# A change to a kernel

A Trainium2 kernel in raw Bass. Each change is traced through the code before it is run; then its result is given, and at the end why.

## The inputs

From the reference program:

~~~python
D_MODEL = 1024
BATCH = 1
SEQ = 256
DEPTH = 1
HEAD_DIM = 64
N_NSA_HEADS = 8
N_NSA_KV = 2
NSA_REP = N_NSA_HEADS // N_NSA_KV
N_FOX_HEADS = 4
N_SB_HEADS = 4
D_NSA = N_NSA_HEADS * HEAD_DIM
D_FOX = N_FOX_HEADS * HEAD_DIM
D_SB = N_SB_HEADS * HEAD_DIM
D_MIX = D_NSA + D_FOX + D_SB
N_NSA_BRANCH = 3
CMP_LEN = 32
CMP_STRIDE = 16
CMP_HIDDEN = 128
SEL_LEN = 64
SEL_TOPK = 16
WINDOW = 512
Q_BLOCK = 128
N_EXPERTS = 32
TOP_K = 4
D_EXPERT = D_MODEL
SWIGLU_LIMIT = 7.0
SWIGLU_ALPHA = 1.702
MOE_BLOCK = 256
DEEPNORM_ALPHA = (2 * DEPTH) ** 0.25
DEEPNORM_BETA = (8 * DEPTH) ** -0.25
LN_EPS = 1e-5
RMS_EPS = 1e-6
NEG_INF = -1e30
FORGET_BIAS_INIT = 3.0
COL_NSA_Q = D_NSA
COL_NSA_KV = N_NSA_BRANCH * 2 * N_NSA_KV * HEAD_DIM
COL_NSA_GATE = N_NSA_BRANCH * N_NSA_HEADS
COL_FOX_QKV = 3 * D_FOX
COL_FOX_F = N_FOX_HEADS
COL_SB_QKV = 3 * D_SB
OFF_NSA_KV = COL_NSA_Q
OFF_NSA_GATE = OFF_NSA_KV + COL_NSA_KV
OFF_FOX_QKV = OFF_NSA_GATE + COL_NSA_GATE
F32 = jnp.float32
~~~

The reference program's inputs, by name, type and shape:

~~~text
x: float32 [1, 256, 1024]
w_in: float32 [1, 1024, 2844]
b_in: float32 [1, 2844]
cmp_pos_k: float32 [1, 32, 64]
cmp_pos_v: float32 [1, 32, 64]
cmp_w1_k: float32 [1, 2048, 128]
cmp_w2_k: float32 [1, 128, 64]
cmp_w1_v: float32 [1, 2048, 128]
cmp_w2_v: float32 [1, 128, 64]
g_out: float32 [1, 1024]
w_out: float32 [1, 1024, 1024]
ln1_g: float32 [1, 1024]
ln1_b: float32 [1, 1024]
router_w: float32 [1, 1024, 32]
router_b: float32 [1, 32]
w_gate_up: float32 [1, 32, 1024, 2048]
b_gate_up: float32 [1, 32, 2048]
w_down: float32 [1, 32, 1024, 1024]
b_down: float32 [1, 32, 1024]
ln2_g: float32 [1, 1024]
ln2_b: float32 [1, 1024]
~~~

## The kernel

This version passes the check below. Parts that the changes do not touch are left out, as marked.

~~~python
from contextlib import ExitStack
import concourse.bass as bass
from concourse import mybir
ALU = mybir.AluOpType
ACT = mybir.ActivationFunctionType
AX = mybir.AxisListType
F32 = mybir.dt.float32
BF16 = mybir.dt.bfloat16
U32 = mybir.dt.uint32
I32 = mybir.dt.int32
P = 128
TOKENS = 256
TB = TOKENS // P
D = 1024
KT = D // P
DH = 64
# ... lines 17 to 27 left out
SCALE = DH ** -0.5
LN_EPS, RMS_EPS = 1e-5, 1e-6
LIMIT, SWIGLU_ALPHA = 7.0, 1.702
MASKED = -1e30
NOT_ROUTED = -4096.0
N_ROWS, G_OUT_COL = 57, 49
GELU_C = 0.7978845608028654
# ... lines 35 to 41 stand in the diff
                 router_w, router_b, w_gu, b_gu, w_dn, b_dn, ln2_g, ln2_b, out):
    with ExitStack() as ctx:
        def sb(name, cols, dt=F32):
            return ctx.enter_context(nc.sbuf_tensor(name, [P, cols], dt))
        def sem(name):
            return ctx.enter_context(nc.semaphore(name))
        GU = KT * 2 * D
        WB = sb("WB", 2 * GU + KT * D)
# ... lines 50 to 56 stand in the diff
            def take(cols, **shape):
                a = region[:, at[0]:at[0] + cols]
                at[0] += cols
                if shape:
# ... lines 61 to 64 left out
        X = sb("X", TB * D)
        x_sb = X[:, :].rearrange("p (b d) -> p b d", b=TB)
        S1 = sb("S1", KT * TOKENS)
        oT = S1[:, :].rearrange("p (k t) -> p k t", k=KT)
        bgu = S1[:, :]
        S2 = sb("S2", 6656)
        take = carver(S2[:, :])
        x1T = take(KT * TOKENS, k=KT, t=TOKENS)
        xT = x1T
# ... lines 74 to 86 left out
        actT = take(512, c=4, s=P)
# ... lines 88 to 121 left out
        before = take(2 * P)
# ... lines 123 to 141 left out
        le_ones = take(256)
# ... lines 143 to 153 left out
        VCZ = take(512, h=8, d=DH)
# ... lines 155 to 157 left out
        take = carver(S2[:, 5888:])
# ... lines 159 to 165 left out
        take = carver(reg_a[:, 0:GU // 2])
        fbias = take(4 * 384, h=4, k=384)
        strict_add = take(768)
        strict_01 = take(768)
# ... lines 170 to 176 stand in the diff
        cols = take(N_ROWS)
        posT = cols[:, 0:32]
        mx = [take(4) for _ in range(3)]
        nmx = [take(4) for _ in range(3)]
# ... lines 181 to 184 left out
        lf = take(TB * 4, b=TB, h=4)
        lt = take(TB * 4, b=TB, h=4)
        ncq = take(TB * 4, b=TB, h=4)
        cmx = take(16)
# ... lines 189 to 215 stand in the diff
        by_act = {"kc", "vc", "ks", "kw", "fk0", "fk1", "bk0", "bk1"}
        ready, n_dve, n_act = {}, 0, 0
        for o in outputs:
            if o in by_act:
                n_act += 1
                ready[o] = ("ev_act", n_act)
            else:
                n_dve += 1
                ready[o] = ("ev_dve", n_dve)
        units = [(b, r) for r in range(4) for b in ("sel", "win")] + [("fox", 0), ("fox", 1)]
        NU = len(units)
        NSA = 8
# ... lines 228 to 234 left out
        def need(eng, what):
            n, v = ready[what]
            eng.wait_ge(s[n], v)
        def chain(eng, name):
            n = [0]
            def link(ins):
                n[0] += 1
                ins.then_inc(s[name], 1)
                eng.wait_ge(s[name], n[0])
            return link
        @block.sync
        def _(sp_):
            sp = sp_
            sp.dma_start(x_sb, x[0].rearrange("(b p) d -> p b d", p=P)).then_inc(s["x_in"], 16)
            w_v = w_in[0].rearrange("(k p) n -> p k n", p=P)
            for dst, src in ((rows[0:16, :], pos_k[0].rearrange("(j a) d -> j (a d)", a=2)),
                             (rows[16:32, :], pos_v[0].rearrange("(j a) d -> j (a d)", a=2)),
                             (rows[32:37, :], b_in[0, C_KC:C_KC + 5 * P].rearrange("(r n) -> r n", n=P)),
                             (rows[37:41, :].rearrange("r (g d) -> r g d", g=2),
                              b_in[0, 0:C_KC].rearrange("(g r d) -> r g d", g=2, r=4)),
                             (rows[41:45, :], b_in[0, C_FQ:C_FQ + 4 * P].rearrange("(r n) -> r n", n=P)),
                             (rows[45:49, :], b_in[0, C_BQ:C_BQ + 4 * P].rearrange("(r n) -> r n", n=P)),
                             (rows[49:53, :].rearrange("r (g d) -> r g d", g=2),
                              g_out[0, 0:512].rearrange("(g r d) -> r g d", g=2, r=4)),
# ... lines 259 to 276 stand in the diff
                kk = KT // GU_CHUNKS
                src = gu_v[2 * i + par] if isinstance(i, int) else gu_v[bass.ds(2 * i + par, 1)].rearrange("e p k n -> (e p) k n")
                sp.dma_start(gu_slot[par][:, kk * c:kk * c + kk, :], src[:, kk * c:kk * c + kk, :]).then_inc(s_gul[par][c], 16)
            def load_dn(i, par, c):
                kk = KT // DN_CHUNKS
                src = dn_v[2 * i + par] if isinstance(i, int) else dn_v[bass.ds(2 * i + par, 1)].rearrange("e p k n -> (e p) k n")
                sp.dma_start(dn_slot[:, kk * c:kk * c + kk, :], src[:, kk * c:kk * c + kk, :]).then_inc(s_dnl[par][c], 16)
            def count_extra_blocks(e):
                n = sp.value_load(nx[0:1, e:e + 1] if isinstance(e, int) else nx[0:1, bass.ds(e, 1)], min_val=0, max_val=MAX_EXTRA)
# ... lines 286 to 299 stand in the diff
            sp.wait_ge(s["ssqm"], 6)
            xcount = sp.alloc_register("sp_extra_blocks")
            sp.reg_mov(xcount, 0)
            for c in (0, 1):
                load_gu(0, 0, c)
            for c in range(1, GU_CHUNKS):
                load_gu(0, 1, c)
# ... lines 307 to 309 left out
            sp.wait_ge(s["routed"], 1)
            with sp.Fori(0, PAIRS - 1) as i:
                for par in range(2):
                    count_extra_blocks(2 * i + par)
                    for c in range(GU_CHUNKS):
                        xc = use_by_extra_blocks(c)
                        sp.wait_ge(s["guc"], i * (2 * GU_CHUNKS) + (par * GU_CHUNKS + c + 1))
                        sp.wait_ge(s["xguc"], xc)
                        load_gu(i + 1, par, c)
                    for c in range(DN_CHUNKS):
                        xc = use_by_extra_blocks(c)
                        sp.wait_ge(s["dn_used"], i * (2 * DN_CHUNKS) + (par * DN_CHUNKS + c + 1))
                        sp.wait_ge(s["xdnc"], xc)
                        load_dn(i + par, 1 - par, c)
            count_extra_blocks(N_EXPERTS - 2)
            for c in range(DN_CHUNKS):
                xc = use_by_extra_blocks(c)
                sp.wait_ge(s["dn_used"], (N_EXPERTS - 2) * DN_CHUNKS + c + 1)
                sp.wait_ge(s["xdnc"], xc)
                load_dn(PAIRS - 1, 1, c)
            sp.wait_ge(s["guc"], (N_EXPERTS - 1) * GU_CHUNKS)
            sp.wait_ge(s["xguc"], use_by_extra_blocks(GU_CHUNKS - 1))
            for t, src in ((fg, ln2_g), (fb, ln2_b)):
                sp.dma_start(t, src[0:1, :].broadcast_to([P, D])).then_inc(s["ln2_ld"], 16)
            for b in range(TB):
                sp.wait_ge(s["fout"], b + 1)
                sp.dma_start(out[0, P * b:P * b + P, :], yf[:, b, :]).then_inc(s["outd"], 16)
            sp.wait_ge(s["outd"], 16 * TB)
        @block.gpsimd
        def _(pool):
# ... lines 340 to 347 left out
            sel_op(out=causal[:, P:384], in_=causal[:, P:384], compare_op=ALU.is_ge, fill=MASKED, base=P,
                   pattern=[[-1, 256]], channel_multiplier=1).then_inc(s["tables"], 1)
            pool.iota(dist[:, 0:P], [[1, P]], base=0, channel_multiplier=-1,
                      allow_small_or_imprecise_dtypes=True).then_inc(s["tables"], 1)
            pool.iota(dist[:, P:384], [[1, 256]], base=-P, channel_multiplier=-1,
                      allow_small_or_imprecise_dtypes=True).then_inc(s["tables"], 1)
            for t in (kzs, kzw, fkz, bqz, kv2[0], kv2[1]):
                pool.memset(t, 0.0).then_inc(s["zer"], 1)
            link(pool.memset(le_ones, -1.0))
            sel_op(out=le_ones[:, 0:P], in_=le_ones[:, 0:P], compare_op=ALU.is_ge, fill=0.0, base=0,
                   pattern=[[1, P]], channel_multiplier=-1).then_inc(s["tables"], 1)
            link(pool.memset(neg_ge, -1.0))
            sel_op(out=neg_ge, in_=neg_ge, compare_op=ALU.is_ge, fill=0.0, base=0,
                   pattern=[[-1, P]], channel_multiplier=1).then_inc(s["tables"], 1)
            pool.iota(iota_s, [[1, SLOTS]], base=0, channel_multiplier=0,
                      allow_small_or_imprecise_dtypes=True).then_inc(s["tables"], 1)
            link(pool.iota(pidx, [[0, SLOTS]], base=0, channel_multiplier=1, allow_small_or_imprecise_dtypes=True))
            pool.tensor_scalar(pidx[32:64, :], pidx[32:64, :], -32.0, None, ALU.add).then_inc(s["tables"], 1)
            pool.wait_ge(s["tables"], 7)
            link(pool.memset(avail, 1.0))
            sel_op(out=avail[:, 0:1], in_=avail[:, 0:1], compare_op=ALU.is_ge, fill=0.0, base=-(CMP_LEN - 1),
                   pattern=[[0, 1]], channel_multiplier=1).then_inc(s["tables"], 1)
            pool.memset(half, -0.5).then_inc(s["tables"], 1)
            pool.memset(ones1, 1.0).then_inc(s["tables"], 1)
            link(pool.memset(before, 1.0))
            sel_op(out=before[:, 0:P], in_=before[:, 0:P], compare_op=ALU.is_ge, fill=0.0, base=-1,
                   pattern=[[1, P]], channel_multiplier=-1).then_inc(s["tables"], 1)
            pool.iota(dc, [[-P, TB], [CMP_STRIDE, 16]], base=CMP_LEN - 1, channel_multiplier=-1,
                      allow_small_or_imprecise_dtypes=True).then_inc(s["masks"], 1)
            link(pool.memset(vmask, 1.0))
            link(sel_op(out=vmask, in_=vmask, compare_op=ALU.is_ge, fill=0.0, base=0, pattern=[[-16, 8]],
                        channel_multiplier=1))
            sel_op(out=vmask, in_=vmask, compare_op=ALU.is_ge, fill=0.0, base=15, pattern=[[16, 8]],
                   channel_multiplier=-1).then_inc(s["masks"], 1)
            pool.memset(kcz, 0.0).then_inc(s["masks"], 1)
# ... lines 383 to 389 stand in the diff
                            pattern=[[0, 2], [1, 256]], channel_multiplier=-1))
                sel_op(out=t[:, 512:768], in_=t[:, 512:768], compare_op=ALU.is_ge, fill=fill, base=-1,
                       pattern=[[0, 2], [1, P]], channel_multiplier=-1).then_inc(s["masks"], 1)
            pool.wait_ge(s["ttr"], NSA)
            pool.tensor_scalar(y, x_sb, ALPHA, None, ALU.mult).then_inc(s["xa"], 1)
            for j in range(2):
                pool.wait_ge(s["zcp"], j + 1)
                if j == 0:
                    pool.wait_ge(s["masks"], 6)
                pool.tensor_tensor(zm[j], zc[j], strict_add, ALU.add).then_inc(s["zmk"], 1)
            for g in range(3):
                pool.wait_ge(s["rms_in"], g + 1)
                pool.tensor_tensor(rms[:, 2 * g:2 * g + 2], rms[:, 2 * g:2 * g + 2], half[:, 0:2], ALU.pow)\
                    .then_inc(s["rms_p"], 1)
            for b in range(TB):
                pool.wait_ge(s["lnstat"], b + 1)
                pool.tensor_tensor(st[:, 24 + 4 * b + 2:24 + 4 * b + 3], st[:, 24 + 4 * b + 1:24 + 4 * b + 2],
                                   half[:, 0:1], ALU.pow).then_inc(s["lnp"], 1)
            for b in range(TB):
                pool.wait_ge(s["fin"], b + 1)
                pool.tensor_tensor(st[:, 24 + 4 * b + 2:24 + 4 * b + 3], st[:, 24 + 4 * b + 1:24 + 4 * b + 2],
                                   half[:, 0:1], ALU.pow).then_inc(s["flnp"], 1)
        @block.scalar
        def _(act):
            link = chain(act, "a_self")
            for dst, src in ((w2sb[:, 0:DH], w2_k[0]), (w2sb[:, DH:2 * DH], w2_v[0]),
                             (rb, router_b[0:1, :].broadcast_to([P, N_EXPERTS]))):
                act.dma_start(dst, src).then_inc(s["smalls"], 16)
            for b in (1, 3):
                act.wait_ge(s["xt_ps"], b + 1)
                act.activation(xT[:, 2 * b:2 * b + 2, :].rearrange("p k t -> p (k t)"), PB[b][:, :], ACT.Copy)\
                   .then_inc(s["xt_sb"], 1)
            act.wait_ge(s["kvp_ok"], 1)
            act.wait_ge(s["zer"], 6)
            def bias_copy(dst, src, name, p0, p1):
                return act.activation(dst, src, ACT.Identity, bias=cols[p0:p1, bcol[name]:bcol[name] + 1])
            def evict(n):
                name = outputs[n]
# ... lines 428 to 434 stand in the diff
                    bias_copy(d[64:128, 1, 0:255], ps[64:128, 1:256], name, 64, 128)
                    bias_copy(d[64:128, 0, 0:255], ps[0:64, 1:256], name, 0, 64)
                    bias_copy(d[0:64, 1, 0:256], ps[64:128, 0:256], name, 64, 128).then_inc(s["ev_act"], 1)
                elif name in ("bk0", "bk1"):
                    bias_copy(bk[:, int(name[-1]), :], ps[:, 0:256], name, 0, 128).then_inc(s["ev_act"], 1)
                else:
                    d = {"ks": kzs, "kw": kzw, "fk0": fkz[:, 0], "fk1": fkz[:, 1]}[name]
                    bias_copy(d[0:64, 0, :], ps[0:64, 0:256], name, 0, 64)
                    bias_copy(d[64:128, 1, :], ps[64:128, 0:256], name, 64, 128).then_inc(s["ev_act"], 1)
            for n in range(len(early)):
                evict(n)
            act.wait_ge(s["hid_dve"], 1)
            act.activation(hu[0:64, :], hu[0:64, :], ACT.Tanh).then_inc(s["hid_act"], 1)
            act.wait_ge(s["g_in"], 1)
            act.activation(gs, gs, ACT.Exp, scale=-1.0).then_inc(s["g_exp"], 1)
            act.wait_ge(s["cexp_in"], 1)
            act.activation(Lc, Lc, ACT.Exp).then_inc(s["cexp"], 1)
            def exps(u):
                act.wait_ge(s["ttr"], u + 1)
# ... lines 454 to 457 left out
                ins.then_inc(s["exp"], 1)
            def pta(u):
                act.wait_ge(s["pts"], 2 * u + 1)
                if u >= 2:
                    act.wait_ge(s["pv"], u - 1)
                act.activation(PT[u % 2][:, 0:384], PB[4][:, 0:384], ACT.Copy).then_inc(s["pta"], 1)
            def squares(i):
                kind, r = o_order[i]
                last = {"nsa": 2 * r + 2, "fox": 9 + r, "sb": NU + 1 + r}[kind]
                act.wait_ge(s["pv"], last)
                ps = PB[6 + i % 2][:, 0:256]
                g = {"nsa": 0, "fox": 1, "sb": 2}[kind]
                first = r == 0
                if not first:
                    act.wait_ge(s["ssq_acc"], sum(1 for k, rr_ in o_order[:i] if rr_ > 0))
                link(act.activation(ssq[:, g, :] if first else sq, ps, ACT.Square))
                act.activation(oT[:, i, :], ps, ACT.Copy, scale=cols[:, G_OUT_COL + i:G_OUT_COL + i + 1]).then_inc(s["oscaled"], 1)
# ... lines 475 to 488 stand in the diff
                    link(act.activation(lt, lt, ACT.Exp, scale=-1.0))
                    act.activation(lt, lt, ACT.Ln, bias=1.0).then_inc(s["lf_act"], 1)
            for j in range(2):
                act.wait_ge(s["zcp"], j + 1)
                link(act.activation(sp[j], zc[j], ACT.Abs))
                link(act.activation(sp[j], sp[j], ACT.Exp, scale=-1.0))
                if j == 0:
                    exps(NSA)
            for j in range(2):
                act.activation(sp[j], sp[j], ACT.Ln, bias=1.0).then_inc(s["sps"], 1)
            exps(NSA + 1)
            pta(NSA)
            for j in range(2):
                act.wait_ge(s["arg"], j + 1)
                act.activation(zm[j], zm[j], ACT.Exp).then_inc(s["aexp"], 1)
# ... lines 504 to 509 left out
            act.dma_start(bgu[0:N_EXPERTS, :], b_gu[0]).then_inc(s["bgu_ld"], 16)
            act.dma_start(bgu[32:32 + N_EXPERTS, 0:D], b_gu[0][:, D:2 * D]).then_inc(s["bgu_ld"], 16)
            for b in range(TB):
                for h in range(2):
                    act.wait_ge(s["x1t"], 2 * b + h + 1)
                    act.activation(x1T[:, 4 * h:4 * h + 4, P * b:P * b + P],
                                   PB[x1t_bank(b, h)][:, :].rearrange("p (k t) -> p k t", k=4), ACT.Copy)\
                       .then_inc(s["x1tsb"], 1)
            for b in range(TB):
                act.wait_ge(s["ract"], b + 1)
                act.activation(lg[:, b, :], lg[:, b, :], ACT.Exp).then_inc(s["rsum"], 1)
            act.wait_ge(s["ysz"], 1)
            act.dma_start(ysb[0:N_EXPERTS, :, :], b_dn[0].rearrange("e (h d) -> e h d", h=2)).then_inc(s["bdn_ld"], 16)
            act.wait_ge(s["wt_ps"], 1)
            act.wait_ge(s["ysz"], 2)
# ... lines 525 to 600 left out
        def _(pe):
            mm_, tr = pe.matmul, pe.transpose
            def mm(o, l, r, start, stop):
                return mm_(o, l, r, start=start, stop=stop, skip_group_check=True)
            pe.wait_ge(s["x_in"], 16)
            pe.wait_ge(s["cst"], 1)
            for b4 in range(4):
# ... lines 608 to 611 left out
                ins.then_inc(s["xt_ps"], 1)
            pe.wait_ge(s["rows_ld"], 16 * 8)
            tr(PB[7][:, 0:N_ROWS], rows[0:N_ROWS, :], ident[0:N_ROWS, 0:N_ROWS]).then_inc(s["rows_ps"], 1)
            pe.wait_ge(s["xt_sb"], 4)
            def project(n):
                name = outputs[n]
# ... lines 618 to 640 stand in the diff
            pe.wait_ge(s["kvp_ok"], 3)
            pe.wait_ge(s["w1ld"], 32)
            for j in range(16):
                for kv in range(2):
# ... lines 645 to 648 left out
            ins.then_inc(s["hid"], 1)
            project(8)
            pe.wait_ge(s["hid_dve"], 2)
            tr(PB[5][:, 0:64], hx[0:64, :], ident[0:64, 0:64]).then_inc(s["hidt"], 1)
            project(9)
            pe.wait_ge(s["hidt_sb"], 1)
            pe.wait_ge(s["smalls"], 48)
            mm(PB[6][0:64, 0:32], w2sb[:, 0:DH], hidT[:, 0:32], True, True)
            mm(PB[6][64:128, 0:32], w2sb[:, 0:DH], hidT[:, 0:32], True, True)
            mm(PB[7][:, 0:DH], hidV, w2sb[:, DH:2 * DH], True, True).then_inc(s["kcv"], 1)
            project(10)
            pe.wait_ge(s["kcv_sb"], 1)
# ... lines 661 to 665 left out
            ins.then_inc(s["csc"], 1)
            project(11)
            def scores(u):
                kind, r = units[u]
                q, kz = {"sel": (qn, kzs), "win": (qn, kzw), "fox": (fq, fkz[:, r] if kind == "fox" else None)}[kind]
                if u >= 1:
                    pe.wait_ge(s["ttr"], u)
                if u == NSA:
                    pe.wait_ge(s["fb_ok"], 1)
                b0, b1 = PB[2], PB[3]
                mm(b0[:, 0:256], q[:, r, 0:P], kz[:, :, 0:P], True, True)
                mm(b1[:, :], q[:, r, P:256], kz[:, :, :], True, True).then_inc(s["sc"], 1)
            def transposes(u):
                pe.wait_ge(s["scaled"], u + 1)
                l = L[u % 3]
                for h in range(2):
                    if u >= 1:
# ... lines 683 to 688 stand in the diff
            def values(u):
                kind, r = units[u]
                i = o_index[("nsa", r)] if kind != "fox" else o_index[(kind, r)]
                ps = PB[6 + i % 2]
                if kind != "win" and i >= 2:
                    pe.wait_ge(s["oscaled"], i - 1)
                pe.wait_ge(s["pta"], u + 1)
                pe.wait_ge(s["ptb"], u + 1)
                for h in range(2):
                    c = {"sel": V_SEL + DH * h, "win": V_WIN + DH * h, "fox": V_FOX + P * r + DH * h}[kind]
                    o = ps[64 * h:64 * h + 64, :]
                    p = PT[u % 2][:, 384 * h:384 * h + 384]
                    mm(o[:, 0:256], V[:, 0, c:c + DH], p[:, 0:256], kind != "win", False)
                    ins = mm(o[:, P:256], V[:, 1, c:c + DH], p[:, 256:384], False, kind == "fox")
# ... lines 703 to 712 stand in the diff
                    ins.then_inc(s["pct"], 1)
                if 2 <= t < NSA + 2:
# ... lines 715 to 735 stand in the diff
            def sb_sums(j):
                pe.wait_ge(s["spm"], j + 1)
                v0 = PB[2 * j + 1][:, :].rearrange("p (h t) -> p h t", h=2)
                mm(PB[2 * j + 1][:, :], neg_ge, sp[j][:, 0:512], True, False)
                mm(v0[:, :, P:256], le_ones[:, P:256], sp[j][:, 512:768], False, True)
                mm(PB[2 * j][:, 0:256], neg_ge, sp[j][:, 512:768], True, True).then_inc(s["incl"], 1)
            def sb_values(j):
                i = 6 + j
                pe.wait_ge(s["oscaled"], i - 1)
                pe.wait_ge(s["aexp"], j + 1)
                for h in range(2):
                    c = V_SB + P * j + DH * h
                    o = PB[6 + i % 2][64 * h:64 * h + 64, :]
                    mm(o[:, 0:256], V[:, 0, c:c + DH], zm[j][:, 256 * h:256 * h + 256], True, False)
                    ins = mm(o[:, P:256], V[:, 1, c:c + DH], zm[j][:, 512 + P * h:512 + P * h + P], False, True)
                ins.then_inc(s["pv"], 1)
            def group_squares(g):
                pe.wait_ge(s["ssq_acc"], (3, 4, 5)[g])
                if g > 0:
                    pe.wait_ge(s["rms_in"], g)
                for b in range(TB):
                    mm(PB[0][:, 2 * g + b:2 * g + b + 1], ssq[:, g, P * b:P * b + P], ones1, g == 0 and b == 0,
                       True).then_inc(s["ssqm"], 1)
            def out_project(n):
                g, b, h = op_order[n]
                bank = PB[op_bank[n]]
                pe.wait_ge(s["oscaled"], (4, 6, 8)[g])
                if n >= 5:
                    pe.wait_ge(s["ymix"], n - 4)
                if n == 3:
                    pe.wait_ge(s["pta"], NU)
                if n == 4:
                    pe.wait_ge(s["ptb"], NU)
                for k in op_k[g]:
# ... lines 770 to 783 stand in the diff
            sb_sums(0)
            pe.wait_ge(s["ttr"], NU)
            sb_sums(1)
            values(NSA)
            transposes(NSA + 1)
            pe.wait_ge(s["wo_ld"], 48)
            pe.wait_ge(s["arg"], 1)
            group_squares(0)
            out_project(0)
            values(NSA + 1)
            pe.wait_ge(s["arg"], 2)
# ... lines 795 to 805 left out
            pe.wait_ge(s["ln_ld"], 48)
            for b in range(TB):
                pe.wait_ge(s["x1ok"], b + 1)
                if b == 1:
                    pe.wait_ge(s["ymix"], 12)
                for h in range(2):
                    for k in range(4):
                        ins = tr(PB[x1t_bank(b, h)][:, P * k:P * k + P], x_sb[:, b, P * (4 * h + k):P * (4 * h + k) + P], ident)
                    ins.then_inc(s["x1t"], 1)
            for b in range(TB):
                pe.wait_ge(s["x1tsb"], 2 * b + 2)
                for k in range(KT):
                    ins = mm(PB[b][:, 0:N_EXPERTS], x1T[:, k, P * b:P * b + P], rw[:, k, :], k == 0, k == KT - 1)
                ins.then_inc(s["lgt"], 1)
# ... lines 820 to 964 left out
            with pe.Fori(0, PAIRS - 1) as i:
# ... lines 966 to 981 left out
                pe.wait_ge(s["ysb_ok"], 2 * i + 3)
                pe.wait_ge(s["ysb_dv"], 2 * i + 2)
                combine()
            pe.wait_ge(s["actT"], N_EXPERTS - 1)
            gate_up(1, PAIRS, N_EXPERTS)
            pe.wait_ge(s["ct_sb"], PAIRS)
# ... lines 988 to 992 left out
            pe.wait_ge(s["ysb_ok"], N_EXPERTS + 1)
            pe.wait_ge(s["ysb_dv"], N_EXPERTS)
            combine()
        @block.vector
        def _(dve):
            link = chain(dve, "v_self")
            ts, tt, stt, cp = dve.tensor_scalar, dve.tensor_tensor, dve.scalar_tensor_tensor, dve.tensor_copy
            dve.wait_ge(s["tables"], 3)
# ... lines 1001 to 1003 left out
            for b in (0, 2):
                dve.wait_ge(s["xt_ps"], b + 1)
                cp(xT[:, 2 * b:2 * b + 2, :].rearrange("p k t -> p (k t)"), PB[b][:, :]).then_inc(s["xt_sb"], 1)
            dve.wait_ge(s["rows_ps"], 1)
            cp(cols, PB[7][:, 0:N_ROWS]).then_inc(s["kvp_ok"], 1)
            dve.wait_ge(s["kvp_ok"], 1)
            dve.wait_ge(s["bv_ld"], 64)
            dve.wait_ge(s["zer"], 6)
            def evict(n):
                name = outputs[n]
# ... lines 1014 to 1020 stand in the diff
                    c, w, at, _ = toks[base]
                    ins = tt(V[:, int(name[-1]), at:at + w], ps[:, 0:w], bV[:, at:at + w], ALU.add)
                elif base[0] == "q":
                    ins = ts(qn[:, int(base[1]), :], ps[:, 0:256], bias(0, P), SCALE, ALU.add, ALU.mult)
                elif base[0] == "f":
                    ins = ts(fq[:, int(base[2]), :], ps[:, 0:256], bias(0, P), SCALE, ALU.add, ALU.mult)
                else:
                    j = int(base[2])
                    ts(bqz[0:64, j, 0, :], ps[0:64, 0:256], bias(0, 64), SCALE, ALU.add, ALU.mult)
                    ins = ts(bqz[64:128, j, 1, :], ps[64:128, 0:256], bias(64, P), SCALE, ALU.add, ALU.mult)
                ins.then_inc(s["ev_dve"], 1)
            dve.wait_ge(s["ev_act"], 2)
            for kv in range(2):
# ... lines 1034 to 1039 left out
                ins.then_inc(s["kvp_ok"], 1)
            for n in range(8):
                evict(n)
            dve.wait_ge(s["ev_dve"], ready["vw.1"][1])
            ts(gs, V[:, :, V_GATE:V_GATE + 24], -80.0, None, ALU.max).then_inc(s["g_in"], 1)
            dve.wait_ge(s["hid"], 1)
# ... lines 1046 to 1048 left out
            tt(hu[0:64, :], h2[0:64, :], hx[0:64, :], ALU.mult).then_inc(s["hid_dve"], 1)
            dve.wait_ge(s["hid_act"], 1)
            stt(hx[0:64, :], hu[0:64, :], 1.0, hx[0:64, :], ALU.add, ALU.mult).then_inc(s["hid_dve"], 1)
            evict(8)
            dve.wait_ge(s["masks"], 4)
# ... lines 1054 to 1090 left out
            def ttr(u):
# ... lines 1092 to 1104 left out
                ts(nmx[u % 3], m, -1.0, None, ALU.mult).then_inc(s["ttr"], 1)
            def scale(u):
                kind, r = units[u]
                dve.wait_ge(s["exp"], u + 1)
# ... lines 1109 to 1117 left out
                ins.then_inc(s["scaled"], 1)
            def ptb(u):
                dve.wait_ge(s["pts"], 2 * u + 2)
                if u >= 2:
                    dve.wait_ge(s["pv"], u - 1)
                cp(PT[u % 2][:, 384:768], PB[5][:, 0:384]).then_inc(s["ptb"], 1)
            def add_square(i):
                kind, r = o_order[i]
                if r > 0:
                    dve.wait_ge(s["oscaled"], i + 1)
                    a = ssq[:, {"nsa": 0, "fox": 1, "sb": 2}[kind], :]
                    tt(a, a, sq, ALU.add).then_inc(s["ssq_acc"], 1)
                    dve.wait_ge(s["ssq_acc"], sum(1 for _, q in o_order[:i + 1] if q > 0))
            for t in range(NSA + 3):
                if t < NSA:
                    ttr(t)
                if t == 0:
                    compressed_probabilities()
                if 1 <= t < NSA + 1:
                    scale(t - 1)
                if 2 <= t < NSA + 2:
# ... lines 1139 to 1156 stand in the diff
                ins = stt(fbias[:, h, P:384], ps, ncq[:, 1, h:h + 1], causal[:, P:384], ALU.subtract, ALU.add)
            ins.then_inc(s["fb_ok"], 1)
            dve.wait_ge(s["fb_ok"], 1)
            def copy_sb_scores(j):
                dve.wait_ge(s["zs"], j + 1)
                cp(zc[j][:, 512:768], PB[0][:, 0:256])
                cp(zc[j][:, 0:512], PB[1][:, :]).then_inc(s["zcp"], 1)
            def softplus(j):
                dve.wait_ge(s["sps"], j + 1)
                dve.wait_ge(s["zmk"], j + 1)
                link(stt(sp[j], zc[j], 0.0, sp[j], ALU.max, ALU.add))
                tt(sp[j], sp[j], strict_01, ALU.mult).then_inc(s["spm"], 1)
            def sb_exponent(j):
                dve.wait_ge(s["incl"], j + 1)
# ... lines 1171 to 1179 stand in the diff
            scale(NSA + 1)
            ptb(NSA)
            sb_exponent(0)
            sb_exponent(1)
            ptb(NSA + 1)
            def mean_square(g):
                dve.wait_ge(s["ssqm"], 2 * g + 2)
                ts(rms[:, 2 * g:2 * g + 2], PB[0][:, 2 * g:2 * g + 2], 1.0 / (512, 256, 256)[g], RMS_EPS, ALU.mult,
                   ALU.add).then_inc(s["rms_in"], 1)
            def add_mixed(n):
                g, b, h = op_order[n]
                dve.wait_ge(s["op"], n + 1)
                dve.wait_ge(s["rms_p"], g + 1)
                if n > 0:
                    dve.wait_ge(s["ymix"], n)
                yh = y[:, b, 512 * h:512 * h + 512]
                stt(yh, PB[op_bank[n]][:, :], rms[:, 2 * g + b:2 * g + b + 1], yh, ALU.mult, ALU.add)\
                    .then_inc(s["ymix"], 1)
            mean_square(0)
            dve.wait_ge(s["xa"], 1)
# ... lines 1200 to 1238 left out
                dve.tensor_reduce(msk[:, b, :], oh4[:, b, :, :], AX.X, ALU.add).then_inc(s["route"], 1)
# ... lines 1240 to 1260 left out
            def one_hots(step):
                ins = None
                for e in range(2):
                    for b in range(TB):
                        pc, wc = curp[:, 2 * e + b:2 * e + b + 1], curw[:, 2 * e + b:2 * e + b + 1]
# ... lines 1266 to 1320 left out
            def extra_blocks(t, activations_done):
                at = (lambda a: a[:, t:t + 1, :]) if isinstance(t, int) else (lambda a: a[:, bass.ds(t, 1), :])
# ... lines 1323 to 1386 left out
~~~

## The check

Each version is built for the chip and then run in the instruction-level simulator with its race detector on. The run must end, and the outputs must be finite and agree with the reference within bounds. A version can fail by a data race, a semaphore race, a deadlock, NaN or inf, wrong values, a read of memory that it has not written, or a refusal by the build. The simulator fills memory that was never written with NaN and refuses most reads of bytes that still belong to an earlier tile. The race detector takes semaphore waits and drains, with what follows from them, as order. Queue order serves between TensorE's matmuls and transposes, except in the row-tile case below; on another engine it does not order a compute instruction's write after an earlier compute instruction's read, whatever the distance. It also counts as data races, when nothing orders them, two engines on one PSUM bank and 32-partition quadrant, reads included; two matmuls from different row tiles of one tiling mode into one bank and quadrant; and two Pool instructions in which different Q7 cores both read or both write the same 16 partitions, the cores being counted from each operand's start partition. A wait on an engine's compute instruction covers its earlier compute instructions. Most reads of SBUF or PSUM bytes last written under another tensor's name are refused, padding included.

## Change 1, to the kernel above

~~~diff
--- before.py
+++ after.py
@@ -35,7 +35,7 @@
 C_Q, C_KC, C_VC, C_KS, C_VS, C_KW, C_VW, C_GATE = 0, 512, 640, 768, 896, 1024, 1152, 1280
 C_FQ, C_FK, C_FV, C_FF, C_BQ, C_BK, C_BV, D_IN = 1304, 1560, 1816, 2072, 2076, 2332, 2588, 2844
 V_SEL, V_WIN, V_GATE, V_FOX, V_F, V_SB, V_COLS = 0, 128, 256, 280, 536, 540, 796
-W_IN_GROUPS = [(C_KC, C_KS), (C_KS, C_FQ), (0, C_KC), (C_FQ, C_BQ), (C_BQ, D_IN)]
+W_IN_GROUPS = [(C_KC, C_KS), (C_KS, C_FQ), (0, C_KC), (C_FQ, C_FV), (C_FV, C_BQ), (C_BQ, C_BV), (C_BV, D_IN)]
 def slope(head):
     return 2.0 ** (-8.0 * (head + 1) / 8)
 def hybrid_layer(nc, x, w_in, b_in, pos_k, pos_v, w1_k, w2_k, w1_v, w2_v, g_out, w_out, ln1_g, ln1_b,
@@ -50,7 +50,18 @@
         reg_b, reg_a, reg_dn = WB[:, 0:GU], WB[:, GU:2 * GU], WB[:, 2 * GU:2 * GU + KT * D]
         gu_slot = [reg_a.rearrange("p (k n) -> p k n", k=KT), reg_b.rearrange("p (k n) -> p k n", k=KT)]
         dn_slot = reg_dn.rearrange("p (k n) -> p k n", k=KT)
-        w_in_sb = WB[:, GU:GU + KT * D_IN].rearrange("p (k n) -> p k n", k=KT)
+        at = [GU // 2, 0, 0, 0, 0, GU // 4, 0]
+        at[1] = at[0] + KT * (C_KS - C_KC)
+        at[2] = at[1] + KT * (C_FQ - C_KS)
+        at[4] = at[2] + KT * C_KC
+        at[6] = at[4] + KT * (C_BQ - C_FV)
+        lfb_at = at[6] + KT * (D_IN - C_BV)
+        assert lfb_at + TB * 4 * P <= GU + KT * D and KT * (C_FV - C_FQ) == KT * (C_BV - C_BQ) == GU // 4
+        w_in_g = [WB[:, GU + o:GU + o + KT * (b - a)].rearrange("p (k n) -> p k n", k=KT)
+                  for o, (a, b) in zip(at, W_IN_GROUPS)]
+        def w_cols(grp, k, c, n):
+            a = W_IN_GROUPS[grp][0]
+            return w_in_g[grp][:, k, c - a:c - a + n]
         wo_sb = dn_slot
         def carver(region):
             at = [0]
@@ -170,7 +181,7 @@
         zc = [take(768) for _ in range(2)]
         sp = [take(768) for _ in range(2)]
         zm = [take(768) for _ in range(2)]
-        lfb = S2[:, 0:TB * 4 * P].rearrange("p (b h q) -> p b h q", b=TB, h=4)
+        lfb = WB[:, GU + lfb_at:GU + lfb_at + TB * 4 * P].rearrange("p (b h q) -> p b h q", b=TB, h=4)
         take = take_b
         w2sb = take(2 * DH)
         rows = take(P)
@@ -189,27 +200,29 @@
         csm = take(16)
         ones1 = take(1)
         PB = [ctx.enter_context(nc.psum_tensor(f"PB{i}", [P, 512], F32)) for i in range(8)]
-        names = """x_in smalls rows_ld rows_ps bv_ld w1ld wo_ld ln_ld ln2_ld bdn_ld bgu_ld cst zer xt_ps xt_sb proj ev_dve ev_act
-        kvp_ok g_in g_exp hid hid_dve hid_act hidt hidt_sb kcv kcv_sb csc cexp_in cexp pc pct pct_sb logf lf_dve lf_act
-        clq clq_sb fb_ps fb_ok tables masks sc ttr exp scaled pts pta ptb pv sqs oscaled ssq_acc
-        zs zcp zabs sps zmk spm incl arg aexp ssqm rms_in rms_p rms_ok op ymix lnstat lnp lnok x1ok x1t x1tsb lgt
-        route ract rsum cntp routed xin ysz ysb_ok ysb_dv clip upg cur cse xclip xupg xcur wt_ps wt_sb accinit xa
-        ohs oht ga xg_ok guc g_ok sig act at actT dn_used ct ct_sb comb xsec
-        xoh xga xxg xct xctd xgu gu xguc xdnc xgok xsig xact xat xactT xyd fin flnp fout outd v_self a_self p_self""".split()
+        names = """x_in smalls rows_ld rows_ps bv_ld w1ld wo_ld ln_ld ln2_ld bdn_ld bgu_ld cst zer xt_ps xt_sb proj
+        ev_dve ev_act kvp_ok g_in g_exp hid hid_dve hid_act hidt hidt_sb kcv kcv_sb csc cexp_in cexp pc pct
+        pct_sb logf lf_act clq clq_sb fb_ps fb_ok tables masks sc ttr exp scaled pts pta ptb pv oscaled
+        ssq_acc zs zcp sps zmk spm incl arg aexp ssqm rms_in rms_p op ymix lnstat lnp x1ok x1t x1tsb lgt
+        route ract rsum cntp routed xin ysz ysb_ok ysb_dv clip upg cur cse xclip xupg xcur wt_ps xa ohs oht
+        ga xg_ok guc g_ok sig act at actT dn_used ct ct_sb comb xoh xga xxg xct xctd xgu gu xguc xdnc xgok
+        xsig xact xat xactT xyd fin flnp fout outd v_self a_self p_self""".split()
         s = {n: sem("s_" + n) for n in names}
-        s_win = [sem(f"s_win{i}") for i in range(5)]
+        s_win = [sem(f"s_win{i}") for i in range(len(W_IN_GROUPS))]
         s_gul = [[sem(f"s_gul{e}{c}") for c in range(GU_CHUNKS)] for e in range(2)]
         s_dnl = [[sem(f"s_dnl{e}{c}") for c in range(DN_CHUNKS)] for e in range(2)]
         block = ctx.enter_context(nc.Block())
         feat = [("kc", C_KC, 0), ("vc", C_VC, 0), ("ks", C_KS, 1), ("kw", C_KW, 1),
                 ("q0", 0, 2), ("q1", 1, 2), ("q2", 2, 2), ("q3", 3, 2),
                 ("fq0", C_FQ, 3), ("fq1", C_FQ + P, 3), ("fk0", C_FK, 3), ("fk1", C_FK + P, 3),
-                ("bq0", C_BQ, 4), ("bq1", C_BQ + P, 4), ("bk0", C_BK, 4), ("bk1", C_BK + P, 4)]
-        toks = {"vs": (C_VS, 128, V_SEL, 1), "vw": (C_VW, 152, V_WIN, 1), "vf": (C_FV, 260, V_FOX, 3),
-                "vb": (C_BV, 256, V_SB, 4)}
+                ("bq0", C_BQ, 5), ("bq1", C_BQ + P, 5), ("bk0", C_BK, 5), ("bk1", C_BK + P, 5)]
+        toks = {"vs": (C_VS, 128, V_SEL, 1), "vw": (C_VW, 152, V_WIN, 1), "vf": (C_FV, 260, V_FOX, 4),
+                "vb": (C_BV, 256, V_SB, 6)}
         early = ["kc", "vc", "ks", "kw", "vw.0", "vw.1", "q0", "q1", "q2", "q3", "vs.0", "vs.1"]
         late = ["fq0", "fq1", "fk0", "fk1", "vf.0", "vf.1", "bq0", "bq1", "bk0", "bk1", "vb.0", "vb.1"]
         outputs = early + late
+        NL = len(outputs) - 2
+        bank_of = lambda n: PB[n % 2] if n < NL else PB[4 + n - NL]
         fdict = {f[0]: f for f in feat}
         bcol = {"kc": 32, "vc": 33, "ks": 34, "kw": 36, "q0": 37, "q1": 38, "q2": 39, "q3": 40, "fq0": 41, "fq1": 42,
                 "fk0": 43, "fk1": 44, "bq0": 45, "bq1": 46, "bk0": 47, "bk1": 48}
@@ -259,18 +272,13 @@
                              (rows[53:57, :], g_out[0, 512:D].rearrange("(r n) -> r n", n=P))):
                 sp.dma_start(dst, src).then_inc(s["rows_ld"], 16)
             for i, (a, b) in enumerate(W_IN_GROUPS):
-                sp.dma_start(w_in_sb[:, :, a:b], w_v[:, :, a:b]).then_inc(s_win[i], 16)
+                sp.dma_start(w_in_g[i], w_v[:, :, a:b]).then_inc(s_win[i], 16)
                 if i == 2:
                     for kv, w in enumerate((w1_k, w1_v)):
                         sp.dma_start(w1[kv], w[0].rearrange("(j p) n -> p j n", p=P)).then_inc(s["w1ld"], 16)
                 if i == 0:
                     for c, n, at, _ in toks.values():
                         sp.dma_start(bV[:, at:at + n], b_in[0:1, c:c + n].broadcast_to([P, n])).then_inc(s["bv_ld"], 16)
-            sp.wait_ge(s["proj"], len(outputs))
-            for g in range(2):
-                sp.dma_start(wo_sb[64 * g:64 * g + 64, 0:4, :],
-                             w_out[0, 256 * g:256 * g + 256, :].rearrange("(r p) n -> p r n", p=DH)).then_inc(s["wo_ld"], 16)
-            sp.dma_start(wo_sb[:, 4:8, :], w_out[0, 512:1024, :].rearrange("(r p) n -> p r n", p=P)).then_inc(s["wo_ld"], 16)
             gu_v = w_gu[0].rearrange("e (k p) n -> e p k n", p=P)
             dn_v = w_dn[0].rearrange("e (k p) n -> e p k n", p=P)
             def load_gu(i, par, c):
@@ -286,14 +294,23 @@
                 sp.reg_add(xcount, xcount, n)
             def use_by_extra_blocks(c):
                 return sp.snap(sp.snap(xcount, min_val=0, max_val=96) * 4 + (c + 1), min_val=1, max_val=4 * 97)
+            sp.wait_ge(s["proj"], len(early))
+            for c in (2, 3):
+                load_gu(0, 0, c)
+            sp.wait_ge(s["proj"], outputs.index("vf.1") + 1)
+            for g in range(2):
+                sp.dma_start(wo_sb[64 * g:64 * g + 64, 0:4, :],
+                             w_out[0, 256 * g:256 * g + 256, :].rearrange("(r p) n -> p r n", p=DH)).then_inc(s["wo_ld"], 16)
+            sp.wait_ge(s["proj"], len(outputs))
+            sp.wait_ge(s["fb_ps"], 1)
+            sp.dma_start(wo_sb[:, 4:8, :], w_out[0, 512:1024, :].rearrange("(r p) n -> p r n", p=P)).then_inc(s["wo_ld"], 16)
             sp.wait_ge(s["fb_ok"], 1)
             sp.wait_ge(s["ttr"], NSA)
             for t, src in ((lng, ln1_g), (lnb, ln1_b)):
                 sp.dma_start(t, src[0:1, :].broadcast_to([P, D])).then_inc(s["ln_ld"], 16)
             sp.dma_start(rw, router_w[0].rearrange("(k p) e -> p k e", p=P)).then_inc(s["ln_ld"], 16)
-            for c in (2, 3):
-                load_gu(0, 0, c)
             sp.wait_ge(s["pv"], NSA)
+            need(sp, outputs[-1])
             load_gu(0, 1, 0)
             sp.wait_ge(s["pv"], NU + 2)
             sp.wait_ge(s["oscaled"], 8)
@@ -383,7 +400,7 @@
             link(pool.memset(cm, 0.0))
             sel_op(out=cm, in_=cm, compare_op=ALU.is_ge, fill=MASKED, base=-(CMP_LEN - 1),
                    pattern=[[P, TB], [-CMP_STRIDE, 16]], channel_multiplier=1).then_inc(s["masks"], 1)
-            pool.wait_ge(s["proj"], len(outputs))
+            pool.wait_ge(s["proj"], NL)
             for t, base, fill in ((strict_add, 0.0, MASKED), (strict_01, 1.0, 0.0)):
                 link(pool.memset(t, base))
                 link(sel_op(out=t[:, 0:512], in_=t[:, 0:512], compare_op=ALU.is_ge, fill=fill, base=-1,
@@ -428,7 +445,7 @@
                 if name not in by_act:
                     return
                 act.wait_ge(s["proj"], n + 1)
-                ps = PB[n % 2]
+                ps = bank_of(n)
                 if name in ("kc", "vc"):
                     d = kv2[0 if name == "kc" else 1]
                     bias_copy(d[0:64, 0, 0:256], ps[0:64, 0:256], name, 0, 64)
@@ -475,14 +492,15 @@
             for t in range(NSA + 3):
                 if t < NSA:
                     exps(t)
-                if t == 0:
+                if t == 1:
                     act.wait_ge(s["pct"], 1)
                     act.activation(PcT, PB[5][:, 0:256], ACT.Copy).then_inc(s["pct_sb"], 1)
                 if 2 <= t < NSA + 2:
                     pta(t - 2)
                 if t >= 3 and units[t - 3][0] == "win":
                     squares(o_index[("nsa", units[t - 3][1])])
-                evict(len(early) + t)
+                if len(early) + t < NL:
+                    evict(len(early) + t)
                 if t == 6:
                     act.wait_ge(s["ev_dve"], ready["vf.1"][1])
                     link(act.activation(lt, V[:, :, V_F:V_F + 4], ACT.Abs))
@@ -618,23 +636,25 @@
                 base = name.split(".")[0]
                 grp = fdict[base][2] if base in fdict else toks[base][3]
                 pe.wait_ge(s_win[grp], 16)
-                if n >= 2:
+                if n >= NL:
+                    pe.wait_ge(s[("pta", "ptb")[n - NL]], NSA)
+                elif n >= 2:
                     need(pe, outputs[n - 2])
-                ps = PB[n % 2]
+                ps = bank_of(n)
                 for k in range(KT):
                     if base in fdict:
                         c = fdict[base][1]
                         if base[0] == "q":
                             for g in range(2):
                                 h0 = DH * (4 * g + c)
-                                ins = mm(ps[64 * g:64 * g + 64, 0:256], w_in_sb[:, k, h0:h0 + DH], xT[:, k, :],
+                                ins = mm(ps[64 * g:64 * g + 64, 0:256], w_cols(grp, k, h0, DH), xT[:, k, :],
                                          k == 0, k == KT - 1)
                         else:
-                            ins = mm(ps[:, 0:256], w_in_sb[:, k, c:c + P], xT[:, k, :], k == 0, k == KT - 1)
+                            ins = mm(ps[:, 0:256], w_cols(grp, k, c, P), xT[:, k, :], k == 0, k == KT - 1)
                     else:
                         c, w_, _, _ = toks[base]
                         b = int(name[-1])
-                        ins = mm(ps[:, 0:w_], xT[:, k, P * b:P * b + P], w_in_sb[:, k, c:c + w_], k == 0, k == KT - 1)
+                        ins = mm(ps[:, 0:w_], xT[:, k, P * b:P * b + P], w_cols(grp, k, c, w_), k == 0, k == KT - 1)
                 ins.then_inc(s["proj"], 1)
             for n in range(8):
                 project(n)
@@ -683,6 +703,8 @@
                         pe.wait_ge(s["pta" if h == 0 else "ptb"], u)
                     elif h == 0:
                         pe.wait_ge(s["pct_sb"], 1)
+                    if u == NSA:
+                        need(pe, outputs[NL + h])
                     tr(PB[4 + h][:, 0:P], l[:, P * h:P * h + P], ident)
                     tr(PB[4 + h][:, P:256], l[:, 256 + 256 * h:384 + 256 * h], ident)
                     tr(PB[4 + h][:, 256:384], l[:, 384 + 256 * h:512 + 256 * h], ident).then_inc(s["pts"], 1)
@@ -703,10 +725,25 @@
                     if kind == "win":
                         ins = mm(o[:, 0:256], VCZ[:, 2 * r + h, :], PcT, False, True)
                 ins.then_inc(s["pv"], 1)
+            def gate_sums():
+                pe.wait_ge(s["logf"], 1)
+                pe.wait_ge(s["tables"], 11)
+                pe.wait_ge(s["ttr"], NSA)
+                mm(PB[3][:, 0:4], le_ones[:, 0:P], lf[:, 0, :], True, True)
+                mm(PB[3][:, 4:8], le_ones[:, P:256], lf[:, 0, :], False, False)
+                mm(PB[3][:, 4:8], le_ones[:, 0:P], lf[:, 1, :], False, True).then_inc(s["clq"], 1)
+            def gate_rows():
+                pe.wait_ge(s["clq_sb"], 1)
+                pe.wait_ge(s["logf"], 3)
+                for h in range(4):
+                    ps = PB[2 + h // 2][:, 256 * (h % 2):256 * (h % 2) + 256]
+                    mm(ps, lfb[:, 0, h, :], le_ones, h % 2 == 0, False)
+                    ins = mm(ps[:, P:256], lfb[:, 1, h, :], le_ones[:, 0:P], False, True)
+                ins.then_inc(s["fb_ps"], 1)
             for t in range(NSA + 3):
                 if t < NSA:
                     scores(t)
-                if t == 0:
+                if t == 1:
                     pe.wait_ge(s["pc"], 1)
                     for b in range(TB):
                         ins = tr(PB[5][:, P * b:P * b + P], Lc[:, P * b:P * b + P], ident)
@@ -715,21 +752,12 @@
                     transposes(t - 2)
                 if t >= 3:
                     values(t - 3)
-                project(len(early) + t)
-            project(len(outputs) - 1)
-            pe.wait_ge(s["logf"], 1)
-            pe.wait_ge(s["tables"], 11)
-            pe.wait_ge(s["ttr"], NSA)
-            pe.wait_ge(s["ptb"], NSA)
-            mm(PB[5][:, 0:4], le_ones[:, 0:P], lf[:, 0, :], True, True)
-            mm(PB[5][:, 4:8], le_ones[:, P:256], lf[:, 0, :], False, False)
-            mm(PB[5][:, 4:8], le_ones[:, 0:P], lf[:, 1, :], False, True).then_inc(s["clq"], 1)
-            pe.wait_ge(s["logf"], 3)
-            for h in range(4):
-                ps = PB[2 + h // 2][:, 256 * (h % 2):256 * (h % 2) + 256]
-                mm(ps, lfb[:, 0, h, :], le_ones, h % 2 == 0, False)
-                ins = mm(ps[:, P:256], lfb[:, 1, h, :], le_ones[:, 0:P], False, True)
-            ins.then_inc(s["fb_ps"], 1)
+                if len(early) + t < NL:
+                    project(len(early) + t)
+                if t == NSA:
+                    gate_sums()
+                if t == NSA + 1:
+                    gate_rows()
             def sb_scores(j):
                 mm(PB[0][:, 0:256], bk[:, j, P:256], bqz[:, j, :, P:256], True, True)
                 mm(PB[1][:, :], bk[:, j, 0:P], bqz[:, j, :, :], True, True).then_inc(s["zs"], 1)
@@ -770,14 +798,15 @@
                     ins = mm(bank[:, :], oT[:, k, P * b:P * b + P], wo_sb[:, k, 512 * h:512 * h + 512],
                              k == op_k[g][0], k == op_k[g][-1])
                 ins.then_inc(s["op"], 1)
-            for o in outputs[-2:]:
+            for o in outputs[NL - 2:NL]:
                 need(pe, o)
-            need(pe, "bk1")
             need(pe, "bq1")
             sb_scores(0)
+            project(NL)
             scores(NSA)
             pe.wait_ge(s["zcp"], 1)
             sb_scores(1)
+            project(NL + 1)
             scores(NSA + 1)
             transposes(NSA)
             pe.wait_ge(s["zcp"], 2)
@@ -1014,7 +1043,7 @@
                 if name in by_act:
                     return
                 dve.wait_ge(s["proj"], n + 1)
-                ps = PB[n % 2]
+                ps = bank_of(n)
                 base = name.split(".")[0]
                 bias = lambda p0, p1: cols[p0:p1, bcol[base]:bcol[base] + 1]
                 if base in toks:
@@ -1139,18 +1168,20 @@
                     ptb(t - 2)
                 if t >= 3 and units[t - 3][0] == "win":
                     add_square(o_index[("nsa", units[t - 3][1])])
-                evict(len(early) + t)
+                if len(early) + t < NL:
+                    evict(len(early) + t)
                 if t == 7:
                     dve.wait_ge(s["lf_act"], 1)
                     stt(lf, V[:, :, V_F:V_F + 4], 0.0, lt, ALU.min, ALU.subtract).then_inc(s["logf"], 1)
-            evict(len(outputs) - 1)
-            dve.wait_ge(s["logf"], 1)
-            dve.wait_ge(s["proj"], len(outputs))
-            for b in range(TB):
-                cp(lfb[:, b, :, :], lf[:, b, :].unsqueeze(2).broadcast_to([P, 4, P])).then_inc(s["logf"], 1)
-            dve.wait_ge(s["clq"], 1)
-            link(cp(ncq.rearrange("p b h -> p (b h)"), PB[5][:, 0:8]))
+                    dve.wait_ge(s["logf"], 1)
+                    for b in range(TB):
+                        cp(lfb[:, b, :, :], lf[:, b, :].unsqueeze(2).broadcast_to([P, 4, P])).then_inc(s["logf"], 1)
+                if t == NSA + 1:
+                    dve.wait_ge(s["clq"], 1)
+                    cp(ncq.rearrange("p b h -> p (b h)"), PB[3][:, 0:8]).then_inc(s["clq_sb"], 1)
+            dve.wait_ge(s["clq_sb"], 1)
             dve.wait_ge(s["fb_ps"], 1)
+            dve.wait_ge(s["proj"], NL)
             for h in range(4):
                 ps = PB[2 + h // 2][:, 256 * (h % 2):256 * (h % 2) + 256]
                 stt(fbias[:, h, 0:P], ps[:, 0:P], ncq[:, 0, h:h + 1], causal[:, 0:P], ALU.subtract, ALU.add)
@@ -1171,9 +1202,11 @@
                 tt(zm[j][:, 512:768], zm[j][:, 512:768], PB[2 * j][:, 0:256], ALU.add)
                 tt(zm[j][:, 0:512], zm[j][:, 0:512], PB[2 * j + 1][:, :], ALU.add).then_inc(s["arg"], 1)
             copy_sb_scores(0)
+            evict(NL)
             ttr(NSA)
             copy_sb_scores(1)
             scale(NSA)
+            evict(NL + 1)
             ttr(NSA + 1)
             softplus(0)
             softplus(1)
~~~

### Trace

1. The hunks, in order.
 - `W_IN_GROUPS` goes from 5 groups to 7.
 - `w_in_sb` becomes `w_in_g`, with offsets `at` and a helper `w_cols`. `lfb` moves from S2 to WB.
 - The semaphore list loses some names, `s_win` has 7, group numbers change, and `NL` and `bank_of` appear.
 - Sync: `load_gu(0, 0, 2/3)` and the `wo_sb` loads move earlier or split, and `need(sp, outputs[-1])` is added.
 - Pool waits for `proj` at `NL`.
 - Act and PE: the PcT step moves to t == 1, and the loops stop at `NL`.
 - PE: `project` uses PB4/PB5 for the last two outputs, `transposes(NSA)` gains waits, and the gate matmuls move into the loop, the gate sums on PB3.
 - DVE: evictions move, and `clq_sb` is used.

2. Layout, with GU = 16384 and offsets from WB column GU.
 - Group 0 is 8192..10240.
 - Group 1 (536 columns × 8 = 4288) is 10240..14528.
 - Group 2 is 14528..18624.
 - Group 4 (260 × 8 = 2080) is 18624..20704.
 - Group 6 is 20704..22752.
 - Groups 3 and 5 are 0..4096 and 4096..8192.
 - `lfb` is 22752..23776, under the bound 24576.
 - Both asserted products are 4096, so the asserts hold and no two groups overlap.

3. Column lookup. `vw` is 1152..1304 in group 1, `fk1` ends at 1816 in group 3, `vf` is 1816..2076 in group 4, `bk1` ends at 2588 in group 5, and `vb` ends at 2844 in group 6. Every `w_cols` slice stays in its group, and each `s_win[grp]` has one DMA of 16.

4. Does the early `load_gu(0, 0, c)` overwrite live weights? Chunks 2 and 3 cover k = 4..7, columns 8192..16384, which touch groups 0, 1 and 2. The readers are outputs 0..11, and `sp.wait_ge(s["proj"], len(early))` waits for all twelve.

5. `wo_sb[:, 0:4]` covers 16384..20480, parts of groups 2 and 4. `vf.1` is output 17 and the wait is 18, so both groups are finished. `wo_sb[:, 4:8]` covers 20480..24576: the group 4 tail, group 6 and `lfb`. It waits for `proj` 24 and for `fb_ps`, which the last matmul reading `lfb` raises. Three DMAs still give `wo_ld` 48.

6. Reuse of the first half of reg_a: `fbias` to `zm` take 7680 columns over groups 3 and 5. Their last reader is `bk1`, output 21. Pool waits for `proj` 22 before `strict_add`, and DVE waits for `proj` 22 before `fbias`, then `zc`. Outputs 22 and 23 read group 6 and `xT` only.

7. `xT` now stays live until output 23. The visible old writer of S2 columns 0..1024 was `lfb`, which has moved. Could Pool's `y`, released by `ttr` 8 and now only `proj` 22, hit `xT`? Its address is left out. In the passing version PE read `lfb` in the first 1024 columns with nothing ordering `y` after it, so `y` cannot lie there. An overlap with the remaining 1024 columns cannot be excluded from the print, though nothing shows one.

8. `lfb` writes: DVE at t == 7 waits for `logf` 1, then two copies bring it to 3. No DMA has written that tail yet. The name is still WB, so no other tensor's name owns the bytes. PE waits for `logf` 3.

9. Gate sums on PB3 at t == 8. PE waits for `ttr` 8, after which DVE has finished the scores of unit 7. The first matmul clears the bank's bits and sets columns 0:4; the second, start False on columns 4:8, overwrites; the third accumulates, as the Trainium skill's PSUM page describes. DVE copies PB3 and raises `clq_sb`; `gate_rows` waits for it before writing PB3. The same semaphore orders `ncq` for the DVE `stt`.

10. Is there a cycle? Act at t == 6 waits for `vf.1`, evicted by DVE at t == 5. DVE at t == 7 waits for `lf_act`, which Act raises at t == 6. PE at t == 8 waits for `logf` 1, and at t == 9 for `clq_sb`. DVE at t == 9 runs `ptb(7)` first, fed by `transposes(7)`, which PE issued before `gate_rows`; then it waits for `clq`, from PE t == 8. No cycle appears.

11. Loop ends: t = 0..9 handle outputs 12..21 on all three engines. `sb_scores(0)` writes PB0 and PB1, last used by outputs 20 and 21, and `outputs[NL - 2:NL]` waits for both. `bq1` is waited for too.

12. The last two outputs. `project(22)` writes PB4 after `pta` 8, and `project(23)` writes PB5 after `ptb` 8. DVE evicts after `proj` 23 and 24. `transposes(8)` waits for `outputs[22]` before PB4 and for `outputs[23]` before PB5. These waits also put `V_SB` before `sb_values`.

13. Order of the tail. PE: `sb_scores(0)`, project 22, `scores(8)`, `zcp` 1, `sb_scores(1)`, project 23, `scores(9)` on `ttr` 9, `transposes(8)` on `scaled` 9. DVE: copy 0, evict 22, `ttr(8)`, copy 1, `scale(8)`, evict 23, `ttr(9)`. Act's `exps(8)` needs `zcp` 1 and `ttr` 9, both met before `scale(8)`. Every wait looks back.

14. `fb_ok` formerly followed the `vb` evictions and now does not. `load_gu(0, 1, 0)` could then overwrite `bV`; `need(sp, outputs[-1])` closes that. The addresses of `lng`, `lnb` and `rw` are left out. They must survive that chunk's load, so they cannot lie in chunk 0.

15. PcT at t == 1: PE waits for `pc` 1, then writes PB5. `transposes(0)` at t == 2 waits for `pct_sb` before PB4, then PB5. `ttr(1)` and `exps(1)` may now run before PE reads `Lc`. Would `L[1]` share bytes with `Lc`? Those declarations are left out, and nothing printed shows an alias. `scores(1)` writes PB2 and PB3, and the old `scores(0)` already wrote both before the `pc` wait.

16. Names dropped from the list, such as `lf_dve`, `sqs`, `zabs` and `wt_sb`, have no printed use. `clq_sb` remains.

17. Weighing: no printed line gives a fault. The riskiest new access is `project(NL)` and `project(NL + 1)` in PB4/PB5 among the transposes, closed by `need(pe, outputs[NL + h])` and the `pta`/`ptb` waits. What remains is an unseen alias touched by the later PcT step or by the longer life of `xT`, which would be a data race. The forecast is a pass.

Verdict before the run: it passes the check (chance of passing: 82 in 100).

### Result

The version passed the check. It also gave the right result on a Trainium2 chip.

## Why change 1 passed

A near version failed with a data race:

~~~text
RaceCondition: Single-core race (core 0)
WRITE(WB) without proper synchronization with prior op READ(WB) which is DVE instruction #228, but this WRITE is only synchronized with DVE instructions through #210. The current op is SDMA packets on HWDGE queue of SP (qSPDynamicHW) engines 0,1,2,3,4,5,6,7,8,9,10,11,12,13,14,15 (#28 on engine 0).
Prior Instruction I-2846 : DVE TensorTensor wait:S[s_proj]>=24 out=[dt.float32@WB_set+13752:[[40960, 128], [1, 256]]] in=[dt.float32@PB5_set:[[512, 128], [1, 256]], dt.float32@WB_set+2588:[[40960, 128], [1, 256]]] op=AluOpType.add  update:S[s_ev_dve]++1
[cut]
~~~

From that version to this one:

~~~diff
--- before.py
+++ after.py
@@ -311,4 +311,5 @@
             sp.dma_start(rw, router_w[0].rearrange("(k p) e -> p k e", p=P)).then_inc(s["ln_ld"], 16)
             sp.wait_ge(s["pv"], NSA)
+            need(sp, outputs[-1])
             load_gu(0, 1, 0)
             sp.wait_ge(s["pv"], NU + 2)
~~~

The easiest break is `load_gu(0, 1, 0)`, which writes the start of WB, where `bV` lies. The message puts the bias read at `WB_set+2588`; with `V_SB` at 540, `bV` starts at column 2048, and 256 columns are read.

Before the change, DVE made all of its own evictions before it raised `fb_ok`, so `sp.wait_ge(s["fb_ok"], 1)` also covered the last read of `bV`. The change moves the last two evictions to `evict(NL)` and `evict(NL + 1)`, after `fb_ok`. The remaining `sp.wait_ge(s["pv"], NSA)` says nothing of them: values of units 0 to 7 need no `vb` output.

`need(sp, outputs[-1])` closes this by waiting for the `ev_dve` increment of `vb.1`. The near version lacks only that line. Its prior read is DVE #228, a TensorTensor waiting for `s_proj` 24, reading PB5 and raising `s_ev_dve`, so it is `evict(NL + 1)`. The DMA was ordered only after DVE #210. The message does not name the DMA line, but the added wait stands directly before `load_gu(0, 1, 0)` and orders nothing that SP issues before it, so that load, whose chunk covers the start of WB, is the one it orders.

The rule comes from the message and the code: a DMA overwrite needs a wait that covers the last reader, where that reader is a compute instruction of another engine than the one that issues the DMA. The same overwrite on a chip without the line is not run.

The trace in hindsight. The forecast was right. Step 14 decided it: it saw that `fb_ok` no longer follows the `vb` evictions, that chunk 0 could overwrite `bV`, and that `need(sp, outputs[-1])` closes this. The near run confirms exactly that. Recounted: the group offsets, `lfb` at 22752..23776 under 24576, outputs 12..21 in the loop, `bk1` as output 21, and 7680 columns from `fbias` to `zm` all hold. Step 17 ranked the PB4/PB5 projections as riskiest, while the near version shows the `bV` overwrite to be the tested edge. Steps 7, 14 and 15 rested partly on left-out addresses of `y`, `lng`, `lnb`, `rw`, `L` and `Lc`; the pass settles that the checker found no race there. It does not print those addresses.

To carry over. When work is moved past a semaphore that a DMA load waits on, list every buffer the moved instructions read, operands such as a bias tile included, and check that a wait before the overwriting load still covers the last read.
